# A change to a kernel

A Trainium2 kernel in raw Bass. Each change is traced through the code before it is run; then its result is given, and at the end why.

## The inputs

From the reference program:

~~~python
D_MODEL = 1024
BATCH = 1
SEQ = 1024
DEPTH = 2
DEC_BATCH = 8
DEC_SEQ = 16
PAST_LEN = 256
CHUNK = 64
META = 16
N_HEADS = 16
HEAD_DIM = 64
N_KV_A = 2
WINDOW = 128
WIN_CHUNKS = WINDOW // CHUNK
N_KV_B = 1
N_IDX_HEADS = 8
IDX_DIM = 64
TOPK_MAX = 256
Q_BLOCK = 128
D_FF = 2816
CONV_W = 3
NUM_BUCKETS = 32
MAX_DISTANCE = 128
EPS = 1e-6
N_A = (DEPTH + 1) // 2
N_B = DEPTH // 2
QKV_A = (N_HEADS + 2 * N_KV_A) * HEAD_DIM
QKV_B = (N_HEADS + 2 * N_KV_B) * HEAD_DIM
IN_B = QKV_B + N_IDX_HEADS * IDX_DIM + IDX_DIM + N_IDX_HEADS
SPLIT_B = (N_HEADS * HEAD_DIM, (N_HEADS + N_KV_B) * HEAD_DIM, QKV_B,
           QKV_B + N_IDX_HEADS * IDX_DIM, QKV_B + N_IDX_HEADS * IDX_DIM + IDX_DIM)
kernel_name = "hybrid_swa_sink_dsa_convffn_stream_step"
_drawn_inputs = setup_inputs
def setup_inputs(seed: int = 0) -> dict:
    key = jax.random.key(seed)
    ks = jax.random.split(key, 32)
    f32 = jnp.float32
    nbuf = min(WINDOW, PAST_LEN)
    def nrm(k, shape, scale=1.0):
        return jax.random.normal(k, shape, f32) * scale
    return {
        "x_prompt": nrm(ks[0], (BATCH, SEQ, D_MODEL)),
        "x_sample": nrm(ks[1], (DEC_BATCH, DEC_SEQ, D_MODEL)),
        "cache_meta_k_a": nrm(ks[2], (N_A, DEC_BATCH, META, N_KV_A, HEAD_DIM)),
        "cache_meta_v_a": nrm(ks[3], (N_A, DEC_BATCH, META, N_KV_A, HEAD_DIM)),
        "cache_win_k_a": nrm(ks[4], (N_A, DEC_BATCH, nbuf, N_KV_A, HEAD_DIM)),
        "cache_win_v_a": nrm(ks[5], (N_A, DEC_BATCH, nbuf, N_KV_A, HEAD_DIM)),
        "cache_meta_k_b": nrm(ks[6], (N_B, DEC_BATCH, META, N_KV_B, HEAD_DIM)),
        "cache_meta_v_b": nrm(ks[7], (N_B, DEC_BATCH, META, N_KV_B, HEAD_DIM)),
        "cache_k_b": nrm(ks[8], (N_B, DEC_BATCH, PAST_LEN, N_KV_B, HEAD_DIM)),
        "cache_v_b": nrm(ks[9], (N_B, DEC_BATCH, PAST_LEN, N_KV_B, HEAD_DIM)),
        "cache_kidx_b": nrm(ks[10], (N_B, DEC_BATCH, PAST_LEN, IDX_DIM)),
        "state_conv": nrm(ks[11], (DEPTH, DEC_BATCH, CONV_W - 1, D_FF)),
        "meta_tokens": nrm(ks[12], (META, D_MODEL)),
        "rpe_table": nrm(ks[13], (NUM_BUCKETS, N_HEADS), 0.5),
        "g_attn": 1.0 + nrm(ks[14], (DEPTH, D_MODEL), 0.01),
        "g_ffn": 1.0 + nrm(ks[15], (DEPTH, D_MODEL), 0.01),
        "g_final": 1.0 + nrm(ks[16], (D_MODEL,), 0.01),
        "w_qkv_a": nrm(ks[17], (N_A, D_MODEL, QKV_A), D_MODEL ** -0.5),
        "sinks_a": nrm(ks[18], (N_A, N_HEADS), 0.5),
        "w_o_a": nrm(ks[19], (N_A, N_HEADS * HEAD_DIM, D_MODEL), (N_HEADS * HEAD_DIM) ** -0.5),
        "w_in_b": nrm(ks[20], (N_B, D_MODEL, IN_B), D_MODEL ** -0.5),
        "w_o_b": nrm(ks[21], (N_B, N_HEADS * HEAD_DIM, D_MODEL), (N_HEADS * HEAD_DIM) ** -0.5),
        "w_gate": nrm(ks[22], (DEPTH, D_MODEL, D_FF), D_MODEL ** -0.5),
        "w_up": nrm(ks[23], (DEPTH, D_MODEL, D_FF), D_MODEL ** -0.5),
        "conv_w": nrm(ks[24], (DEPTH, CONV_W, D_FF), CONV_W ** -0.5),
        "conv_b": nrm(ks[25], (DEPTH, D_FF), 0.01),
        "w_down": nrm(ks[26], (DEPTH, D_FF, D_MODEL), D_FF ** -0.5),
    }
def setup_inputs(seed=0):
    import zlib
    import numpy as np
    out = dict(_drawn_inputs(seed))
    spreads = {}
    factors = {'g_attn': 2.943, 'g_ffn': 2.876, 'g_final': 5.714, 'sinks_a': 7.798, 'conv_b': 3.336}
    for name, (base, spread) in spreads.items():
        noise = np.random.default_rng([zlib.crc32(name.encode()), seed]).standard_normal(out[name].shape)
        drawn = base * np.exp(spread * noise) if base else spread * noise
        out[name] = __import__('jax').numpy.asarray(drawn.astype(out[name].dtype))
    for name, factor in factors.items():
        out[name] = (out[name] * factor).astype(out[name].dtype)
    return out
~~~

## The kernel

This version passes the check below. Parts that the changes do not touch are left out, as marked.

~~~python
from contextlib import ExitStack
import numpy as np
import concourse.bass as bass
from concourse import mybir
F32 = mybir.dt.float32
F32R = mybir.dt.float32r
I32 = mybir.dt.int32
I16 = mybir.dt.int16
U16 = mybir.dt.uint16
BF16 = mybir.dt.bfloat16
ALU = mybir.AluOpType
ACT = mybir.ActivationFunctionType
P = 128
D_MODEL = 1024
SEQ = 1024
META = 16
DEC_BATCH = 8
# ... lines 18 to 21 left out
HEADS = 16
HD = 64
# ... lines 24 to 32 left out
BIG = 1e30
# ... lines 34 to 36 left out
MAIN = META + SEQ
# ... lines 38 to 40 left out
QT = SEQ // P
GA = 2 + MAIN + DEC_BATCH * (2 + DEC_SEQ)
BAND = 2 * P
FLEN = 384
SUB = DEC_BATCH * (2 + DEC_SEQ)
CW = META + BAND
# ... lines 47 to 78 left out
def build(nc, a, out):
    with ExitStack() as ctx:
        def sem(name):
            return ctx.enter_context(nc.semaphore(name))
# ... lines 83 to 103 left out
        ident = sb("ident", [P, P])
# ... lines 105 to 112 left out
        sinkn = sb("sink_neg", [P, HEADS])
        small = sb("small", [P, 64])
        rs_f = sb("final_scale", [P, 9])
        kth_c = sb("kth", [P, 4, 7])
        row15 = small[:, 0:HEADS]
# ... lines 118 to 125 stand in the diff
            sc_off[t] = off
            off += META + P * (t + 1)
        SCW = off
        hreg = region(
            FULL,
# ... lines 131 to 164 left out
        XH, XL = x12["xh"], x12["xl"]
        first = XL[:, :, META + 512:META + 512 + 288].bitcast(F32)
# ... lines 167 to 176 left out
        q, OH = x3["q"], x3["oh"]
# ... lines 178 to 201 left out
        tb = [psum(f"ps_tr{i}", [P, 512]) for i in range(2)]
# ... lines 203 to 278 left out
        def cols(t):
            return slice(META + P * t, META + P * (t + 1))
# ... lines 281 to 290 left out
        def plan(units, g0):
            steps, g = [], g0
            for n in range(len(units) + 3):
# ... lines 294 to 300 left out
                if 1 <= n <= len(units):
                    blocks = units[n - 1]["blocks"]
# ... lines 303 to 333 left out
        def units_b():
            us = []
            for b in [-1] + list(range(DEC_BATCH)):
                for p in range(2):
# ... lines 338 to 342 left out
                    else:
                        u["blocks"], u["w"] = [(0, 32), (32, P), (160, P)], 288
# ... lines 345 to 358 left out
        NP = QT * HEADS // 2
        LAG = 2
        def key_tiles(layer, t):
            return list(range(max(t - 1, 0), t + 1)) if layer == 0 else list(range(t + 1))
        def value_groups(layer, base):
            groups, load = [], {"dve": 0.0, "act": 0.0}
# ... lines 365 to 382 stand in the diff
        NV = [0, len(VG[0]), len(VG[0]) + len(VG[1])]
        def of_pair(layer, n):
            return [g for g in VG[layer] if g["n"] == n]
        def groups_to(layer, n):
            return NV[layer] + sum(g["n"] <= n for g in VG[layer])
        def thirds(gs):
            a, b = (len(gs) + 2) // 3, (2 * len(gs) + 2) // 3
            return gs[:a], gs[a:b], gs[b:]
        def finished(layer, j):
            g = VG[layer][j - 2 - NV[layer]] if j - 2 >= NV[layer] else None
            return g["n"] if g and g["last"] else None
        def out_bank(layer, n):
            return po if n % 2 == 0 or (layer and n >= 52) else near
        def pt_slot(layer, j):
            if layer == 0:
                k = j % 6
                return x12["pta"][:, k, :] if k < 3 else x4["pta_v"][:, k - 3, :] if k < 5 else x4["pta_s"][:]
            k = (j - NV[1]) % 7
            return hreg["ptb_a"][:, k, :] if k < 2 else hreg["ptb_b"][:, k - 2, :] if k < 5 else x4["ptb_x"][:, k - 5, :]
        SLOTS = (6, 7)
        def xcol(layer, t, r, i):
            if layer == 0:
                return (1 + 288 * r + P * (i - t + 1)) if t else (129 + 160 * r)
            if r == 0:
                return P * i
            near0 = P * (t + 1) + 2 * META
            if t == 0:
                return near0
            return near0 + P * (i - t + 1) if i >= t - 1 else near0 + BAND + P * i
        def meta_col(layer, t):
            return 257 if layer == 0 else P * (t + 1)
        def x_of(layer, n):
            if layer == 0:
                return x12["xa"][:, n % 3, :]
            return x12["xb"][:, n % 3, :] if n % 3 < 2 else x4["xb2"][:]
# ... lines 418 to 421 left out
        def x_keys(layer, t, r):
            a, b = x_span(layer, t, r)
            return (a, b) if layer else (a + (r == 0), b - (r == 1))
        def stat(k, n, r=None):
            o = 6 * k + 2 * (n % 3)
            return rreg["stats"][:, o:o + 2] if r is None else rreg["stats"][:, o + r:o + r + 1]
# ... lines 428 to 481 left out
        ctx_out = sem("conv_context_stores")
        p_sc = sem("pair_scores_done")
        p_far = sem("pair_far_min_done")
        p_meta = sem("pair_meta_min_done")
# ... lines 486 to 497 stand in the diff
        vbd_in = sem("meta_values_in")
        kbd_done = sem("meta_keys_done")
        mn = sb("row_min", [P, 4])
        rsum = sb("row_sum", [P, 4])
        rinv = sb("row_sum_inv", [P, 4])
# ... lines 503 to 526 left out
        def take_probs(eng, copy, s, units, pt, who, unit0):
            n = s["n"]
            for i, (g, i0, blocks) in enumerate(s["t"]):
# ... lines 530 to 532 left out
                eng.wait_ge(pe_tr, g + 1)
                if n >= 3:
                    eng.wait_ge(s_pv, unit0 + n - 2)
                bank, dst = tb[g % 2], pt(n - 1)
                if blocks[0][1] < P:
                    rows = blocks[0][1]
                    ins = copy(dst[0:rows, i0 * P:(i0 + 1) * P], bank[0:rows, 0:P])
                    if len(blocks) > 1:
                        ins = copy(dst[:, (i0 + 1) * P:(i0 + len(blocks)) * P], bank[:, P:len(blocks) * P])
                else:
                    ins = copy(dst[:, i0 * P:(i0 + len(blocks)) * P], bank[:, 0:len(blocks) * P])
                ins.then_inc(tr_out[g % 2], 1)
# ... lines 545 to 553 left out
        def pre_take_a(eng, copy, g, b, n, is_dve=False):
            if is_dve != (g % 2 == 0):
                return
            eng.wait_ge(pe_tr, g + 1)
            if b >= 2:
                eng.wait_ge(s_scores, 2 * (b - 2) + 4)
            copy(x4["kts_a"][:, b % 2, :], tb[g % 2][:, 0:320]).then_inc(tr_out[g % 2], 1)
        def wait_at(eng, s, value, per, i):
            if i is None:
                eng.wait_ge(s, value)
            else:
                eng.wait_ge(s, value + per * i)
# ... lines 566 to 584 left out
        def ffn_dve(dve, l, j0):
            F0 = l * FT
            ga, gb = x4["ga"], x4["gb"]
            gs = ga[:, 2 + MAIN:GA].rearrange("p (b w) -> p b w", b=DEC_BATCH)
# ... lines 589 to 593 left out
            def gate_take(F, u, j, i):
# ... lines 595 to 602 left out
                dve.tensor_tensor(gs[:, :, 2:], src[:, 2, MAIN - 2 * CH:MAIN - 2 * CH + SAMPLE]
                                  .rearrange("p (b t) -> p b t", b=DEC_BATCH), Rs, ALU.mult).then_inc(evac[j % 2], 1)
            def tap_first(F, u, j, i):
                cc, fs = convc[u], at_f(F, i)
                wait_at(dve, cc_done, 2 * F + 1, 4, i)
                dve.tensor_copy(gs[:, :, 0:2], cc[:, 0:16].rearrange("p (b w) -> p b w", b=DEC_BATCH)).then_inc(cc_done, 1)
# ... lines 609 to 612 left out
                dve.tensor_scalar(x4["ac"][:, 0:GA - 2], ga[:, 0:GA - 2], cc[:, 16:17], cc[:, 19:20],
                                  ALU.mult, ALU.add).then_inc(conv_step, 1)
            def tap_next(F, u, w, i):
                cc, ac = convc[u], x4["ac"][:, 0:GA - 2]
                wait_at(dve, conv_step, 3 * F + w, 6, i)
                dve.scalar_tensor_tensor(ac, ga[:, w:w + GA - 2], cc[:, 16 + w:17 + w], ac, ALU.mult, ALU.add).then_inc(conv_step, 1)
# ... lines 619 to 623 left out
            def up(F, u, j, i):
                wait_at(dve, gul_done, F, 2, i)
                wait_at(dve, mm_done, j + 1, 12, i)
                dve.tensor_tensor(c3(gb[:]), pse(j), c3(R[:]), ALU.mult).then_inc(evac[j % 2], 1)
# ... lines 628 to 633 left out
                dve.tensor_tensor(gv, gv, acs, ALU.mult).then_inc(prod_done, 1)
                wait_at(dve, guh_done, F + 1, 2, i)
                dve.tensor_tensor(x3["gu_lo"][:, u, :], gb[:], x3["gu_hi"][:, u, :].bitcast(F32),
                                  ALU.subtract).then_inc(gul_done, 1)
# ... lines 638 to 658 left out
        def take_ctx(eng, copy, g0, who):
            for gi in range(6):
# ... lines 661 to 664 left out
                eng.wait_ge(pe_tr, g + 1)
                copy(x3["ctx_rows"][:, 4 * gi * P:4 * gi * P + n], tb[g % 2][0:18, 0:n]).then_inc(tr_out[g % 2], 1)
# ... lines 667 to 716 left out
        def pre_take_b(eng, copy, g, b, n, is_dve=False):
            if is_dve != (g % 2 == 0):
                return
            eng.wait_ge(pe_tr, g + 1)
            if b >= 2:
                eng.wait_ge(s_scores, NU_A + 2 * (b - 2) + 4)
            copy(x4["kts_b"][:, b % 2, 0:272], tb[g % 2][:, 0:272]).then_inc(tr_out[g % 2], 1)
        block = ctx.enter_context(nc.Block())
        @block.sync
        def _(sp):
# ... lines 727 to 754 left out
            def store_ctx(l, g0):
                sp.wait_ge(tr_out[0], (g0 + 7) // 2)
                sp.wait_ge(tr_out[1], (g0 + 6) // 2)
                rows = x3["ctx_rows"]
                sp.dma_start(out[11][l, 0], rows[0:2, :]).then_inc(ctx_out, 16)
                sp.dma_start(out[17][l].rearrange("b w f -> (b w) f"), rows[2:18, :]).then_inc(ctx_out, 16)
            sp.dma_start(ident[:], a["c_ident"]).then_inc(ident_in, 16)
# ... lines 762 to 791 left out
            sp.dma_start(bias_dram.rearrange("h p f -> h p f"), x4["brow"][:].unsqueeze(1).to_broadcast([HEADS, P, FLEN])).then_inc(bias_out, 16)
# ... lines 793 to 850 left out
            for b in range(DEC_BATCH):
                r = slice(DEC_SEQ * b, DEC_SEQ * (b + 1))
                sp.dma_start(wk[b, keep:, :], x12["ktok"][r, 1, :]).then_inc(stores, 16)
                sp.dma_start(wv[b, keep:, :], rreg["vsam"][r, :]).then_inc(stores, 16)
# ... lines 855 to 950 left out
                tensor=bias_dram.tensor, offset=127, ap=[[FLEN - 1, P], [S, HEADS], [1, BAND]])).then_inc(bb_in, 16)
            sp.wait_ge(vbd_zero, 2)
            for r in range(2):
                sp.dma_start(rreg["vbd"][16 * r:16 * r + 16, 0, HD * r:HD * (r + 1)], kvtok[0:META, 9, HD:]).then_inc(vbd_in, 16)
            for b in range(3, DEC_BATCH):
                load_stream(b)
            for c in range(C_WOB + 3, C_FFB):
                if c == C_WOB + 5:
                    sp.wait_ge(p_pv, NV[2])
                    for m in range(KT):
                        sp.dma_start(h[:, m, :], park_dram[:, m * T:(m + 1) * T]).then_inc(back[m], 16)
                load_w(c)
            load_ffn(1, C_FFB)
            sp.wait_ge(mm_done, J_FIN - KT)
            gf = a["g_final"]
            sp.dma_start(x12["gfin"][:], bass.AP(tensor=gf.tensor, offset=0, ap=[[0, P], [1, D_MODEL]])).then_inc(gf_in, 16)
# ... lines 967 to 975 left out
        def _(pool):
            def split(c, n=P, waits=None):
# ... lines 978 to 982 left out
                pool.tensor_tensor(wlo[c % 3][:, :, 0:n], raw[c % 2][:, :, 0:n],
                                   whi[c % 3][:, :, 0:n].bitcast(F32), ALU.subtract).then_inc(w_split, 1)
# ... lines 985 to 992 left out
            def split_ffn(c0, m):
# ... lines 994 to 997 left out
                with pool.Fori(0, FT // 2 - 1) as i:
                    for k in range(6):
# ... lines 1000 to 1009 left out
                        pool.tensor_tensor(wlo[c % 3][:], raw[c % 2][:], whi[c % 3][:].bitcast(F32),
                                           ALU.subtract).then_inc(w_split, 1)
                for c in range(c0 + 64, c0 + 66):
                    split(c)
            def stage_rows(b, base, n):
# ... lines 1015 to 1020 left out
                rows = rreg["q_rows"][:, (b + 2) % 2, :]
# ... lines 1022 to 1027 left out
                for p in range(2):
                    i_rows = 2 * (b + 1) + p + (2 * (DEC_BATCH + 1) if base else 0)
                    if i_rows:
                        pool.wait_ge(s_qrows, i_rows)
                    r = slice(64 * p, 64 * p + 64)
                    if base:
                        pool.tensor_copy(rows[r, P * p:P * (p + 1)].rearrange("p (k t) -> p k t", k=KT), q[r, :, c]).then_inc(s_qrows, 1)
# ... lines 1035 to 1047 stand in the diff
                if n >= 3:
                    pool.wait_ge(p_tr, groups_to(0, n - 3))
                c0, step = (0, 545) if t else (128, 289)
                pool.tensor_copy(x12["xa"][:, n % 3, c0:c0 + step + 1:step], sinkn[:, 2 * pr:2 * pr + 2]).then_inc(p_sink, 1)
            def add_masks(n):
                t, pr = divmod(n, 8)
                comb = x12["comb"][:, n % 2, :]
                two = x12["bb"][:, 2 * pr:2 * pr + 2, :]
                if n >= 2:
                    pool.wait_ge(p_min, 2 * (NP + n - 2) + 2)
# ... lines 1058 to 1068 left out
                pool.tensor_tensor(dst, bias, mask.unsqueeze(1).to_broadcast([P, 2, mask.shape[1]]), ALU.add).then_inc(p_comb, 1)
# ... lines 1070 to 1075 left out
            pool.wait_ge(s_srow, 2)
            pool.wait_ge(s_zero, 1)
            for n, u in enumerate(UA):
                if u["kind"] == "stream" and u["g"] == 0:
                    stage_rows(u["b"], 0, n)
# ... lines 1081 to 1091 stand in the diff
                pool.wait_ge(evac[j % 2], j // 2 + 1)
                dst = x4["kt2"][:] if i == 5 else q[:, i - 6, :]
                pool.tensor_tensor(dst, dst, R[:], ALU.mult).then_inc(p_scaled, 1)
            for i, (kind, c0, n) in enumerate(proj_b):
                if i == 1:
# ... lines 1097 to 1104 left out
            pool.wait_ge(s_zero, 2)
            for n in range(NU_B):
                if n % 2 == 0:
                    stage_rows(UB[n]["b"], 1, n)
            pool.wait_ge(s_qrows, 4 * (DEC_BATCH + 1))
# ... lines 1110 to 1120 stand in the diff
        def _(pe):
            def tr_free(g):
                if g >= 2:
                    pe.wait_ge(tr_out[g % 2], g // 2)
            def gemm(c, j, x_hi, x_lo, n=P, gate=None):
# ... lines 1126 to 1129 left out
                for k in range(KT):
                    if gate is not None:
                        pe.wait_ge(xl_done, gate + k + 1)
                    for w, x in ((wh, x_hi), (wh, x_lo), (wl, x_hi)):
                        for m in range(NCH):
                            mm = pe.matmul(ps[j % 2][0:n, m, 0:CH], w[:, k, 0:n], x[:, k, m * CH:(m + 1) * CH],
                                           start=(k == 0 and w is wh and x is x_hi), stop=(k == KT - 1 and w is wl))
# ... lines 1137 to 1196 left out
            def attention(units, steps, scores, values):
                n_units = len(units)
                for s in steps:
# ... lines 1200 to 1205 left out
                    if s["ot"] is not None:
                        pr = units[n - 3]["pairs_before"]
                        tr_free(s["ot"])
                        pe.wait_ge(s_oout, scores["pair0"] + pr + 1)
                        pe.transpose(tb[s["ot"] % 2][:, 0:P], scores["op"][:, pr % 2, :], ident[:]).then_inc(pe_tr, 1)
                    if 2 <= n < n_units + 2:
# ... lines 1212 to 1214 left out
                        if u["first"] and scores["pair0"] + u["pairs_before"] >= 1:
                            pe.wait_ge(s_oout, scores["pair0"] + u["pairs_before"])
                        values(n - 2, u)
                    for g, i0, blocks in s["t"]:
# ... lines 1219 to 1221 left out
                        x = scores["x"](n - 1)
                        for i, (c, rows) in enumerate(blocks):
                            mm = pe.transpose(tb[g % 2][0:rows, i * P:(i + 1) * P], x[:, c:c + rows], ident[:])
                        mm.then_inc(pe_tr, 1)
            def prompt(layer, scores, values, meta_values, n_vbd):
# ... lines 1227 to 1239 stand in the diff
                    m = NP * layer + n
                    pe.wait_ge(p_ev[j % 2], j // 2 + 1)
# ... lines 1242 to 1256 stand in the diff
                    mm.then_inc(p_pv, 1)
                for n in range(NP + LAG):
# ... lines 1259 to 1268 stand in the diff
            pe.wait_ge(gains_in, 48)
            for k in range(KT):
                mm = pe.transpose(tb[0][:, k * 5:(k + 1) * 5], x3["grow"][:, k * P:(k + 1) * P], ident[0:5, 0:5])
            mm.then_inc(pe_tr, 1)
            for g in range(1, G_X):
                tt, kk = divmod(g - 1, 2)
# ... lines 1275 to 1277 left out
                for i in range(4):
                    k = 4 * kk + i
                    if tt < 9:
                        mm = pe.transpose(tb[g % 2][:, i * P:(i + 1) * P], x12["x_in"][:, tt, k * P:(k + 1) * P], ident[:])
                    else:
                        mm = pe.transpose(tb[g % 2][:, i * META:(i + 1) * META], x12["m_in"][:, k * P:(k + 1) * P], ident[0:META, 0:META])
                mm.then_inc(pe_tr, 1)
            def constants():
# ... lines 1286 to 1294 left out
                pe.matmul(tb[g % 2][0:HEADS, 0:FLEN], x3["tab"][:], x3["bsel"][:], start=True, stop=True).then_inc(pe_tr, 1)
# ... lines 1296 to 1315 left out
            pe.transpose(tb[g % 2][:, P:2 * P], x4["vf"][:, MAIN:MAIN + SAMPLE], ident[:]).then_inc(pe_tr, 1)
# ... lines 1317 to 1339 left out
            def pair_scores_a(n):
                t, pr = divmod(n, 8)
# ... lines 1342 to 1344 left out
                nw = BAND if t else P
# ... lines 1346 to 1379 left out
            pe.wait_ge(p_out, NP)
# ... lines 1381 to 1491 left out
            def pair_scores_b(n):
                t, pr = divmod(n, 8)
# ... lines 1494 to 1496 left out
                nw = BAND if t else P
# ... lines 1498 to 1502 left out
                if t < 3:
                    if n >= 2:
                        pe.wait_ge(p_min, 2 * (NP + n - 2) + 2)
                    if F:
                        far_part(0, F)
                else:
                    pe.wait_ge(p_min, 2 * (NP + n - 2) + 2)
# ... lines 1510 to 1514 left out
                    pe.wait_ge(p_min, 2 * (NP + n - 1) + 2)
                    if F > 512:
                        far_part(512, F)
                for r in range(2):
                    o_w = o + META * (r == 1 and t < 7)
                    mm = pe.matmul(far[r][:, o_w:o_w + nw], lhs[r], keys[r][:, META + F:META + F + nw], start=True, stop=True)
                if t < 7:
                    for r, o_m in ((0, o + nw), (1, o)):
# ... lines 1523 to 1529 stand in the diff
            def values_b(n, u):
                pt = x12["pts_b"][:, n % 2, :]
                b = u["b"]
                if b >= 0:
# ... lines 1534 to 1537 left out
                for i, ((_, rows), v) in enumerate(zip(u["blocks"], vs)):
                    mm = pe.matmul(o, pt[0:rows, i * P:(i + 1) * P], v, start=(i == 0), stop=(i == len(vs) - 1))
# ... lines 1540 to 1546 left out
            attention(UB, PLAN_B, {"pre": pre_b, "stream": stream_b, "op": rreg["opa"],
# ... lines 1548 to 1554 left out
            pe.wait_ge(p_out, 2 * NP)
# ... lines 1556 to 1567 left out
            for gi in range(18):
# ... lines 1569 to 1572 left out
                for i in range(4):
                    mm = pe.transpose(tb[g % 2][:, P * i:P * (i + 1)], h[:, 4 * kk + i, c], ident[:])
                mm.then_inc(pe_tr, 1)
        def take_rows(eng, copy, g):
            eng.wait_ge(pe_tr, g + 1)
            bank = tb[g % 2]
            if g == 0:
                src, dst = bank[:, 0:40].rearrange("p (k n) -> p k n", k=KT), gT[:]
            elif g < G_X:
                tt, kk = divmod(g - 1, 2)
                if tt < 9:
                    c = cols(tt) if tt < 8 else slice(MAIN, MAIN + SAMPLE)
                    src, dst = bank[:, :].rearrange("p (k n) -> p k n", k=4), h[:, 4 * kk:4 * kk + 4, c]
                else:
                    src = bank[:, 0:4 * META].rearrange("p (k n) -> p k n", k=4)
                    dst = h[:, 4 * kk:4 * kk + 4, 0:META]
            elif g < G_X + 2:
                src, dst = bank[:, 0:20 * FT].rearrange("p (f n) -> p f n", f=FT), convT[:, g - G_X]
            else:
                src, dst = bank[0:HEADS, 0:FLEN], x4["brow"][:]
            copy(dst, src).then_inc(tr_out[g % 2], 1)
        def take_pair_probs(eng, copy, layer, g):
            j, bank, slot = g["j"], tb[g["j"] % 2], pt_slot(layer, g["j"])
# ... lines 1596 to 1607 stand in the diff
            bank = tb[g % 2]
            if i < 2:
                ins = copy(x12["vtok"][:, 4 * i:4 * i + 4, :], bank[:, :].rearrange("p (k n) -> p k n", k=4))
            elif i == 2:
                copy(x12["vmeta"][:], bank[0:META, 0:P])
                ins = copy(rreg["vsam"][:], bank[:, P:2 * P])
            else:
                copy(x12["ktok"][:, 0:2, :], bank[:, 0:2 * P].rearrange("p (k n) -> p k n", k=2))
                ins = copy(x12["ktok"][0:META, 2, :], bank[0:META, 2 * P:3 * P])
            ins.then_inc(tr_out[g % 2], 1)
        @block.scalar
        def _(act):
            def copy(dst, src, scale=1.0):
                return act.activation(dst, src, ACT.Copy, scale=scale)
            def norm(m, j_prev):
# ... lines 1623 to 1634 left out
                for i in range(NCH if m < 4 else 0):
                    act.wait_ge(ss_done, 3 * m + i + 1)
                    act.activation(R[:, i * CH:(i + 1) * CH], tb[i % 2][:, 0:CH], ACT.Sqrt, bias=eps[:, 0:1]).then_inc(ss_out, 1)
            def attention(units, steps, x_of, w_of, op, out_lo, pt, pt_w, unit0, pair0, pre):
                nu = len(units)
                for s in steps:
# ... lines 1641 to 1643 left out
                    if s["ot"] is not None:
                        g, u = s["ot"], units[n - 3]
                        act.wait_ge(pe_tr, g + 1)
                        bank = tb[g % 2]
                        for p in range(2):
                            dst, src = stream_out(OH, u, p, bank)
                            if src is not None:
                                ins = copy(dst, src)
                        ins.then_inc(s_ohi, 1)
                    if n < nu:
# ... lines 1654 to 1657 left out
                        x = x_of(n)[:, 0:w_of(u)]
                        act.activation(x, x, ACT.Exp, bias=mn[:, n % 4:n % 4 + 1], scale=-1.0,
                                       accum_out=rsum[:, n % 4:n % 4 + 1]).then_inc(s_exp, 1)
                    if 2 <= n < nu + 2 and units[n - 2]["last"]:
                        u = units[n - 2]
                        pr = u["pairs_before"]
                        act.wait_ge(s_pv, unit0 + n - 1)
                        act.wait_ge(s_rinv, unit0 + n - 1)
                        i = (n - 2) % 4
                        copy(op[:, pr % 2, :].rearrange("p (a d) -> p a d", a=2),
# ... lines 1668 to 1683 stand in the diff
                    if layer == 0 and r == 0:
                        act.wait_ge(p_sink, n + 1)
                    a, b = x_span(layer, n // 8, r)
                    x = x_of(layer, n)[:, a:b]
                    act.activation(x, x, ACT.Exp, bias=stat(0, n, r), scale=-1.0, accum_out=stat(1, n, r)).then_inc(p_exp, 1)
                for n in range(NP + LAG):
                    parts = thirds(of_pair(layer, n - LAG)) if n >= LAG else ([], [], [])
                    part(parts[0])
                    if n < NP:
                        probs(n, 0)
                    part(parts[1])
# ... lines 1695 to 1702 stand in the diff
            act.wait_ge(tr_out[1], G_X // 2)
            act.wait_ge(dve_setup, 3)
            norm(0, 0)
            for g in range(G_X, G_LOAD):
                take_rows(act, copy, g)
# ... lines 1708 to 1711 left out
            attention(UA, PLAN_A, lambda n: x12["xs_a"][:, n % 3, :], lambda u: u["w"] + 1, rreg["opa"], XL,
# ... lines 1713 to 1728 left out
            def take_cached(b):
# ... lines 1730 to 1733 left out
                copy(x3["kit_s"][:, b % 2, :], tb[g % 2][:, 0:PAST]).then_inc(tr_out[g % 2], 1)
# ... lines 1735 to 1755 left out
            def take_kv_b(g):
# ... lines 1757 to 1759 left out
                copy(hreg["kvtok"][:, k:k + m, :], tb[g % 2][:, 0:P * m].rearrange("p (k n) -> p k n", k=m)).then_inc(tr_out[g % 2], 1)
# ... lines 1761 to 1781 left out
        def _(dve):
            def copy(dst, src):
                return dve.tensor_copy(dst, src)
            def low_part(m, k):
                dve.wait_ge(xh_done, 8 * m + k + 1)
                g = gT[:, k, NORM_G[m]:NORM_G[m] + 1]
                dve.scalar_tensor_tensor(XL[:, k, :], h[:, k, :], g, XH[:, k, :].bitcast(F32),
                                         ALU.mult, ALU.subtract).then_inc(xl_done, 1)
# ... lines 1790 to 1816 left out
            def attention(units, steps, reduce_unit, out_lo, pt, unit0, pair0, pre, between=None):
                nu = len(units)
                for s in steps:
# ... lines 1820 to 1827 left out
                    if 1 <= n <= nu:
                        i = (n - 1) % 4
                        dve.wait_ge(s_exp, unit0 + n)
                        if n >= 5:
                            dve.wait_ge(s_oout, pair0 + units[n - 5]["pairs_before"] + (1 if units[n - 5]["last"] else 0))
                        dve.reciprocal(rinv[:, i:i + 1], rsum[:, i:i + 1]).then_inc(s_rinv, 1)
                    if s["ot"] is not None:
                        g, u = s["ot"], units[n - 3]
                        dve.wait_ge(s_ohi, pair0 + u["pairs_before"] + 1)
                        bank = tb[g % 2]
                        for p in range(2):
                            dst, src = stream_out(out_lo, u, p, bank)
                            hi, _ = stream_out(OH, u, p, bank)
                            if src is not None:
                                ins = dve.tensor_tensor(dst, src, hi.bitcast(F32), ALU.subtract)
                        ins.then_inc(tr_out[g % 2], 1)
                    take_probs(dve, copy, s, units, pt, "dve", unit0)
                    if between is not None:
# ... lines 1846 to 1855 stand in the diff
                            take_pair_probs(dve, copy, layer, g)
                        if finished(layer, g["j"]) is not None:
                            finish(finished(layer, g["j"]))
                for n in range(NP + LAG):
                    parts = thirds(of_pair(layer, n - LAG)) if n >= LAG else ([], [], [])
                    if n < NP:
                        if n >= 3:
                            dve.wait_ge(p_tr, groups_to(layer, n - 3))
# ... lines 1864 to 1867 left out
                    part(parts[0])
                    if 1 <= n <= NP:
                        dve.wait_ge(p_exp, 2 * (NP * layer + n))
                        dve.reciprocal(stat(2, n - 1), stat(1, n - 1)).then_inc(p_rinv, 1)
                    if n < NP and layer == 1:
                        reduce_near(n, 0)
                    part(parts[1])
                    if n < NP:
# ... lines 1876 to 1891 left out
            dve.tensor_tensor(sinkn[:], row15, sinkn[:], ALU.subtract).then_inc(s_srow, 1)
            dve.tensor_tensor(srow[:, :, 2], srow[:, :, 1], srow[:, :, 0], ALU.subtract).then_inc(s_srow, 1)
            for i, (kind, c0, _) in enumerate(proj_a):
# ... lines 1895 to 1897 left out
                if kind == "k":
                    dve.tensor_tensor(c3(x4["kt0"][0:64, :]), src[0:64], c3(R[0:64, :]), ALU.mult)
                    ins = dve.tensor_tensor(c3(x4["kt1"][64:128, :]), src[64:128], c3(R[64:128, :]), ALU.mult)
                elif kind == "v":
                    ins = dve.tensor_tensor(c3(x4["vf"][:]), src, c3(R[:]), ALU.mult)
                else:
                    ins = dve.scalar_tensor_tensor(c3(q[:, c0 // P, :]), src, -HD ** -0.5, c3(R[:]), ALU.mult, ALU.mult)
                ins.then_inc(evac[j % 2], 1)
# ... lines 1906 to 1912 left out
            dve.memset(rreg["vbd"][:], 0.0).then_inc(vbd_zero, 1)
            dve.memset(rreg["q_rows"][:], 0.0).then_inc(s_zero, 1)
            ca = x12["ca"]
            dve.memset(x4["sbias_a"][:, :, 0:META], 0.0).then_inc(ca_done, 1)
            dve.memset(OH[:, :, T - 2:T].bitcast(F32), 0.0).then_inc(pad_done, 1)
            dve.wait_ge(ca_done, 1)
            dve.wait_ge(sb_in, 16 * 32)
            def mask_window():
                dve.wait_ge(ca_in, 80)
                dve.memset(ca[:, :, BAND:BAND + 2 * META], 0.0).then_inc(ca_done, 1)
                dve.memset(first[0:64, :, 64:P], BIG).then_inc(ca_done, 1)
                dve.memset(first[0:64, :, CW - P + META + 64:288], BIG).then_inc(ca_done, 1)
# ... lines 1925 to 1935 left out
            def reduce_pair_a(n, r):
                t, pr = divmod(n, 8)
# ... lines 1938 to 1943 left out
                dve.tensor_tensor_reduce(x_of(0, n)[:, a:b], far[r][:, o:o + w], bias, 1.0,
                                         sinkn[:, 2 * pr + r:2 * pr + r + 1], ALU.add, ALU.min, stat(0, n, r)).then_inc(p_min, 1)
# ... lines 1946 to 1953 left out
            dve.tensor_tensor(c3(x4["kit"][0:72, :]), pse(J_PB)[0:72], c3(R[0:72, :]), ALU.mult).then_inc(evac[J_PB % 2], 1)
            dve.wait_ge(parked, 16)
            dve.wait_ge(ctx_out, 32)
            def take_qi(i):
# ... lines 1958 to 1965 left out
                dve.tensor_tensor(c3(dst[:]), pse(j), c3(R[:]), ALU.mult).then_inc(evac[j % 2], 1)
# ... lines 1967 to 1970 left out
            for par in range(2):
# ... lines 1972 to 1976 left out
                dve.tensor_scalar(kitok[:, 5 * par:5 * par + n, HD:], src[:, :, HD:], wi_scale, None, ALU.mult).then_inc(tr_out[g % 2], 1)
            dve.memset(x4["kit"][64:128, :], 0.0).then_inc(ki_zero, 1)
            take_qi(1)
            def add_scores(n):
# ... lines 1981 to 1985 left out
                if hd == 0:
                    dve.tensor_scalar(dst, src, w, None, ALU.mult).then_inc(ix_acc, 1)
                else:
                    dve.wait_ge(ix_acc, n - 5)
                    dve.scalar_tensor_tensor(dst, src, w, dst, ALU.mult, ALU.add).then_inc(ix_acc, 1)
# ... lines 1991 to 1999 left out
            for b in range(DEC_BATCH):
# ... lines 2001 to 2003 left out
                dve.tensor_scalar(x, x, x3["wi_rows"][:, b:b + 1], None, ALU.mult).then_inc(ix_acc, 1)
# ... lines 2005 to 2011 left out
            def done(ins):
                ins.then_inc(srch, 1)
# ... lines 2014 to 2030 left out
            for c in range(6):
                ins = dve.memset(inadm[c], -BIG)
# ... lines 2033 to 2045 left out
            def flip(fill):
                for c in range(7):
                    x = search_cols(c)
                    ins = dve.tensor_scalar(x, x, sign[:, c:c + 1], None, ALU.mult)
                done(ins)
                for c in range(6):
                    ins = dve.memset(inadm[c], fill)
                done(ins)
            def bits(view, kind, top, rounds, unroll):
                for k in range(unroll + 1):
                    ins = dve.memset(bv[:, k:k + 1], 2.0 ** (top - k))
# ... lines 2057 to 2059 left out
                with dve.Fori(0, rounds) as i:
                    for j in range(unroll):
                        wait_at(dve, cand_new, CAND[kind] + j, unroll, i)
                        dve.tensor_scalar(above, candm, bv[:, j + 1:j + 2], None, ALU.subtract).then_inc(srch, 1)
# ... lines 2064 to 2066 left out
                        dve.scalar_tensor_tensor(candm, pred, bv[:, j:j + 1], above, ALU.mult, ALU.add).then_inc(cand_new, 1)
                    wait_at(dve, cand_new, CAND[kind] + unroll, unroll, i)
                    dve.tensor_scalar(bv, bv, 2.0 ** -unroll, None, ALU.mult).then_inc(srch, 1)
# ... lines 2070 to 2076 left out
            for c in range(7):
                ins = dve.scalar_tensor_tensor(low_kept(c), high_half(c), high[:, c:c + 1], low_half(c), ALU.is_equal, ALU.mult)
# ... lines 2079 to 2093 left out
            def mask_step(c, k, start):
# ... lines 2095 to 2099 left out
                if k == 0:
                    dve.tensor_scalar(x, x, sign[:, c:c + 1], None, ALU.mult).then_inc(srch, 1)
# ... lines 2102 to 2108 left out
                elif k == 3:
                    dve.tensor_scalar(A, x, t1, None, ALU.is_equal)
                    dve.tensor_tensor(n1, K_[:, c:c + 1], cnt[:, c:c + 1], ALU.subtract).then_inc(srch, 1)
                elif k == 4:
                    dve.tensor_tensor_scan(B, A, A, 0.0, ALU.add, ALU.bypass).then_inc(srch, 1)
                elif k == 5:
                    dve.scalar_tensor_tensor(A, B, n1, A, ALU.is_le, ALU.mult).then_inc(srch, 1)
                elif k == 6:
                    dve.scalar_tensor_tensor(A, x, t1, A, ALU.is_gt, ALU.add).then_inc(srch, 1)
                elif k == 7:
                    dve.tensor_scalar(x, A, -BIG, BIG, ALU.mult, ALU.add).then_inc(srch, 1)
# ... lines 2120 to 2130 left out
            dve.memset(rreg["vbd"][:], 0.0).then_inc(vbd_zero, 1)
            dve.memset(rreg["kbd"][:], 0.0).then_inc(kbd_done, 1)
            dve.memset(rreg["q_rows"][:], 0.0).then_inc(s_zero, 1)
# ... lines 2134 to 2136 left out
                dve.tensor_copy(rreg["kbd"][HD * r:HD * (r + 1), META * r:META * (r + 1)],
                                x4["kt2"][HD * r:HD * (r + 1), 0:META]).then_inc(kbd_done, 1)
            dve.memset(OH[:, :, T - 2:T].bitcast(F32), 0.0).then_inc(pad_done, 1)
# ... lines 2140 to 2148 left out
            def reduce_far_b(n, r):
# ... lines 2150 to 2158 left out
                dve.tensor_tensor_reduce(x_of(1, n)[:, x0:x0 + F], far[r][:, f0:f0 + F], mask_b(t)[:, META:META + F],
                                         1.0, BIG, ALU.add, ALU.min, stat(3, n, r)).then_inc(p_far, 1)
            def reduce_near_b(n, r):
# ... lines 2162 to 2170 left out
                c0, nw = (CW * r, CW) if t else (P + 144 * r, 144)
                x0 = far_keys(t) if r == 0 else w
                if t == 7:
                    x_m, x_w = (x0 + BAND, x0) if r == 0 else (x0, x0 + META)
                    c_m, c_w = (c0 + BAND, c0) if r == 0 else (c0, c0 + META)
                    dve.tensor_tensor_reduce(x[:, x_m:x_m + META], near[:, META * r:META * (r + 1)], comb[:, c_m:c_m + META],
                                             1.0, init, ALU.add, ALU.min, stat(3, n, r)).then_inc(p_meta, 1)
                    dve.wait_ge(p_meta, 2 * (n - 56) + r + 1)
                    x0, c0, nw = x_w, c_w, BAND
                dve.tensor_tensor_reduce(x[:, x0:x0 + nw], far[r][:, o:o + nw], comb[:, c0:c0 + nw],
                                         1.0, init, ALU.add, ALU.min, stat(0, n, r)).then_inc(p_min, 1)
# ... lines 2182 to 2195 left out
            for gi in range(18):
# ... lines 2197 to 2199 left out
                dve.scalar_tensor_tensor(x12["yt"][:, tt, 512 * kk:512 * (kk + 1)], tb[g % 2][:], rs_f[:, tt:tt + 1],
                                         x12["gfin"][:, 512 * kk:512 * (kk + 1)], ALU.mult, ALU.mult).then_inc(tr_out[g % 2], 1)
# ... lines 2202 to 2225 left out
~~~

## The check

Each version is built for the chip and then run in the instruction-level simulator with its race detector on. The run must end, and the outputs must be finite and agree with the reference within bounds. A version can fail by a data race, a semaphore race, a deadlock, NaN or inf, wrong values, a read of memory that it has not written, or a refusal by the build. The simulator fills memory that was never written with NaN and refuses most reads of bytes that still belong to an earlier tile.

## Change 1, to the kernel above

~~~diff
--- before.py
+++ after.py
@@ -118,8 +118,8 @@
         FULL = KT * T * 4
         rreg = region(4 * T + 56, [("rms_scale", [P, T], F32)],
                       [("q_rows", [P, 2, 2 * P], F32), ("opa", [P, 2, P], F32),
-                       ("vsam", [P, P], F32), ("vbd", [32, 2, P], F32), ("stats", [P, 24], F32)],
-                      [("skip_rows", [P, 2, 2 * P], F32), ("skip_opa", [P, 2, P], F32), ("kbd", [P, 32], F32)])
+                       ("vsam", [P, P], F32), ("vbd", [P, 2, P], F32), ("stats", [P, 24], F32)],
+                      [("skip_rows", [P, 2, 2 * P], F32), ("o_scaled", [P, 2, P], F32), ("kbd", [P, 32], F32)])
         R = rreg["rms_scale"]
         sc_off, off = {}, 0
         for t in range(2, QT):
@@ -365,18 +365,16 @@
             for n in range(NP):
                 t = n // 8
                 w = (272 if t else 144) if layer == 0 else width_b(t)
-                load["dve"] += 2 * (w + 230) + 450 + (layer and t >= 2) * 460 + (layer and t < 4) * 500
-                load["act"] += 2 * (0.85 * w + 470) + 275
-                blocks = [(r, i) for i in key_tiles(layer, t) for r in range(2)] + ["meta"]
+                load["dve"] += 2 * (w + 300) + 450 + (layer and t >= 2) * 460
+                load["act"] += 2 * (0.85 * w + 470)
+                blocks = [(r, i) for i in key_tiles(layer, t) for r in range(2)] + ["meta", "rinv"]
                 for b0 in range(0, len(blocks), 4):
                     part = blocks[b0:b0 + 4]
-                    nw = sum(b != "meta" for b in part)
-                    cost = {"dve": (170 + 135 * nw) * (nw > 0) + 260 * ("meta" in part),
-                            "act": (180 + 106 * nw) * (nw > 0) + 280 * ("meta" in part)}
+                    cost = {"dve": 165 + 132 * len(part), "act": 180 + 105 * len(part)}
                     who = min(cost, key=lambda e: load[e] + cost[e])
                     load[who] += cost[who]
                     groups.append({"n": n, "t": t, "blocks": part, "who": who, "j": base + len(groups),
-                                   "first": b0 == 0, "last": "meta" in part})
+                                   "first": b0 == 0, "last": "rinv" in part})
             return groups
         VG = [value_groups(0, 0)]
         VG.append(value_groups(1, len(VG[0])))
@@ -486,12 +484,12 @@
         p_min = sem("pair_row_min_done")
         p_exp = sem("pair_probs_done")
         p_rinv = sem("pair_row_sum_inverse_done")
-        p_norm = sem("pair_probs_scaled")
         p_tr = sem("pair_probs_transposed")
         p_ev = [sem("pair_probs_out0"), sem("pair_probs_out1")]
         p_pv = sem("pair_values_done")
         p_ohi = sem("pair_output_hi_done")
         p_out = sem("pair_output_lo_done")
+        p_mul = sem("pair_output_scaled")
         p_sink = sem("pair_sinks_set")
         p_comb = sem("pair_bias_plus_mask_done")
         vbd_zero = sem("meta_values_zeroed")
@@ -1035,13 +1033,14 @@
                     else:
                         pool.tensor_copy(rows.rearrange("p (g a k t) -> p g a k t", g=KV_A, a=2, t=DEC_SEQ)[r, :, p],
                                                q[r, :, c].rearrange("p (g k) t -> p g k t", g=KV_A)).then_inc(s_qrows, 1)
-            def norm_pair(layer, n):
-                t, m = n // 8, NP * layer + n
-                pool.wait_ge(p_rinv, m + 1)
-                for r in range(2):
-                    a, b = x_keys(layer, t, r)
-                    x = x_of(layer, n)[:, a:b]
-                    pool.tensor_scalar(x, x, stat(2, n, r), None, ALU.mult).then_inc(p_norm, 1)
+            def split_output(layer, n):
+                t, pr = divmod(n, 8)
+                m = NP * layer + n
+                o = rreg["o_scaled"][:, n % 2, :]
+                pool.wait_ge(p_mul, m + 1)
+                pool.tensor_copy(OH[:, pr, cols(t)], o).then_inc(p_ohi, 1)
+                pool.wait_ge(p_ohi, m + 1)
+                pool.tensor_tensor(XL[:, pr, cols(t)], o, OH[:, pr, cols(t)].bitcast(F32), ALU.subtract).then_inc(p_out, 1)
             def set_sinks(n):
                 t, pr = divmod(n, 8)
                 pool.wait_ge(p_sc, 1)
@@ -1081,11 +1080,11 @@
                     pool.wait_ge(s_qrows, 2 * (u["b"] + 2))
                 pool.wait_ge(pe_tr, UA[n - 3]["t_end"]) if n >= 3 else pool.wait_ge(mm_done, J_WOA)
                 pool.tensor_copy(x12["xs_a"][:, n % 3, 0:1], srow[:, u["g"], 2:3]).then_inc(s_sink, 1)
-            for n in range(NP + 1):
+            for n in range(NP + LAG + 1):
                 if n < NP:
                     set_sinks(n)
-                if n >= 1:
-                    norm_pair(0, n - 1)
+                if n >= LAG + 1:
+                    split_output(0, n - LAG - 1)
             split_ffn(C_FFA, 1)
             def scale_rows(i):
                 j = J_PB + i
@@ -1110,11 +1109,11 @@
             pool.wait_ge(bb_in, 16)
             pool.wait_ge(masks, 8)
             add_masks(0)
-            for n in range(NP + 1):
+            for n in range(NP + LAG + 1):
                 if n + 1 < NP:
                     add_masks(n + 1)
-                if n >= 1:
-                    norm_pair(1, n - 1)
+                if n >= LAG + 1:
+                    split_output(1, n - LAG - 1)
             split_ffn(C_FFB, 3)
             add_squares(4)
         @block.tensor
@@ -1227,13 +1226,19 @@
                 def transposes(g):
                     j, n, t = g["j"], g["n"], g["t"]
                     if g["first"]:
-                        pe.wait_ge(p_norm, 2 * (NP * layer + n) + 2)
+                        pe.wait_ge(p_exp, 2 * (NP * layer + n) + 2)
                     if j >= 2:
                         pe.wait_ge(p_ev[j % 2], j // 2)
                     x = x_of(layer, n)
                     for i, b in enumerate(g["blocks"]):
-                        c, rows = (meta_col(layer, t), 2 * META) if b == "meta" else (xcol(layer, t, *b), P)
-                        mm = pe.transpose(tb[j % 2][0:rows, P * i:P * (i + 1)], x[:, c:c + rows], ident[:])
+                        if b == "rinv":
+                            pe.wait_ge(p_rinv, NP * layer + n + 1)
+                            for r in range(2):
+                                mm = pe.matmul(tb[j % 2][HD * r:HD * (r + 1), P * i:P * (i + 1)],
+                                               stat(2, n, r).to_broadcast([P, HD]), ident[:], start=True, stop=True)
+                        else:
+                            c = meta_col(layer, t) if b == "meta" else xcol(layer, t, *b)
+                            mm = pe.transpose(tb[j % 2][:, P * i:P * (i + 1)], x[:, c:c + P], ident[:])
                     mm.then_inc(p_tr, 1)
                 def products(g):
                     j, n = g["j"], g["n"]
@@ -1242,15 +1247,15 @@
                     if g["first"]:
                         single = layer and n >= 52
                         if m >= 2 or single:
-                            pe.wait_ge(p_out, m if single else m - 1)
+                            pe.wait_ge(p_mul, m if single else m - 1)
                     bank, slot, tiles = out_bank(layer, n), pt_slot(layer, j), key_tiles(layer, g["t"])
                     for i, b in enumerate(g["blocks"]):
                         p = slot[:, P * i:P * (i + 1)]
                         if b == "meta":
                             if n == 0:
                                 pe.wait_ge(vbd_in, n_vbd)
-                            mm = pe.matmul(bank[:, 0:P], meta_values(n % 8), p[0:2 * META, :], start=False, stop=True)
-                        else:
+                            mm = pe.matmul(bank[:, 0:P], meta_values(n % 8), p, start=False, stop=True)
+                        elif b != "rinv":
                             r, tile = b
                             mm = pe.matmul(bank[HD * r:HD * (r + 1), 0:P], values(n % 8, tile), p,
                                            start=(tile == tiles[0]), stop=False)
@@ -1259,10 +1264,13 @@
                     if n < NP:
                         scores(n)
                     if n >= LAG:
-                        for g in of_pair(layer, n - LAG):
-                            transposes(g)
-                            if g["j"] - 2 >= NV[layer]:
-                                products(VG[layer][g["j"] - 2 - NV[layer]])
+                        gs = of_pair(layer, n - LAG)
+                        for i in range(0, len(gs), 2):
+                            for g in gs[i:i + 2]:
+                                transposes(g)
+                            for g in gs[i:i + 2]:
+                                if g["j"] - 2 >= NV[layer]:
+                                    products(VG[layer][g["j"] - 2 - NV[layer]])
                 for g in VG[layer][-2:]:
                     products(g)
             pe.wait_ge(ident_in, 16)
@@ -1523,7 +1531,7 @@
                         mm = pe.matmul(far[r][:, o_m:o_m + META], lhs[r], keys[r][:, 0:META], start=True, stop=True)
                 else:
                     if n == 56:
-                        pe.wait_ge(p_out, NP + 52)
+                        pe.wait_ge(p_mul, NP + 52)
                         pe.wait_ge(kbd_done, 3)
                     mm = pe.matmul(near[:, 0:2 * META], q[:, pr, cols(t)], rreg["kbd"][:], start=True, stop=True)
                 mm.then_inc(p_sc, 1)
@@ -1596,12 +1604,11 @@
             eng.wait_ge(p_tr, j + 1)
             if j - SLOTS[layer] >= NV[layer]:
                 eng.wait_ge(p_pv, j - SLOTS[layer] + 1)
-            nw = sum(b != "meta" for b in g["blocks"])
-            if nw:
-                ins = copy(slot[:, 0:P * nw], bank[:, 0:P * nw])
-            if g["last"]:
-                ins = copy(slot[0:2 * META, P * nw:P * (nw + 1)], bank[0:2 * META, P * nw:P * (nw + 1)])
-            ins.then_inc(p_ev[j % 2], 1)
+            old = VG[layer][j - SLOTS[layer] - NV[layer]] if j - SLOTS[layer] >= NV[layer] else None
+            if old and old["last"]:
+                eng.wait_ge(p_mul, NP * layer + old["n"] + 1)
+            w = P * len(g["blocks"])
+            copy(slot[:, 0:w], bank[:, 0:w]).then_inc(p_ev[j % 2], 1)
         def take_kv_a(eng, copy, g):
             eng.wait_ge(pe_tr, g + 1)
             i = g - G_KV_A
@@ -1668,16 +1675,10 @@
                              po[:, 0:HD].unsqueeze(1).to_broadcast([P, 2, HD]), rinv[:, i:i + 1]).then_inc(s_oout, 1)
                     take_probs(act, copy, s, units, pt, "act", unit0)
             def prompt(layer):
-                def finish(n):
-                    t, pr = divmod(n, 8)
-                    act.wait_ge(p_pv, groups_to(layer, n))
-                    copy(OH[:, pr, cols(t)], out_bank(layer, n)[:, 0:P]).then_inc(p_ohi, 1)
                 def part(gs):
                     for g in gs:
                         if g["who"] == "act":
                             take_pair_probs(act, copy, layer, g)
-                        if finished(layer, g["j"]) is not None:
-                            finish(finished(layer, g["j"]))
                 def probs(n, r):
                     m = NP * layer + n
                     act.wait_ge(p_min, 2 * m + r + 1)
@@ -1695,8 +1696,6 @@
                     if n < NP:
                         probs(n, 1)
                     part(parts[2])
-                for n in sorted({g["n"] for g in VG[layer][-2:] if g["last"]}):
-                    finish(n)
             for g in range(1, G_X, 2):
                 take_rows(act, copy, g)
             act.wait_ge(tr_out[0], (G_X + 1) // 2)
@@ -1846,10 +1845,14 @@
                         between(n)
             def prompt(layer, reduce_far, reduce_near, between=None):
                 def finish(n):
-                    t, pr = divmod(n, 8)
-                    dve.wait_ge(p_ohi, NP * layer + n + 1)
-                    dve.tensor_tensor(XL[:, pr, cols(t)], out_bank(layer, n)[:, 0:P],
-                                      OH[:, pr, cols(t)].bitcast(F32), ALU.subtract).then_inc(p_out, 1)
+                    m = NP * layer + n
+                    g = of_pair(layer, n)[-1]
+                    i = len(g["blocks"]) - 1
+                    dve.wait_ge(p_pv, g["j"] + 1)
+                    if m >= 2:
+                        dve.wait_ge(p_out, m - 1)
+                    dve.tensor_tensor(rreg["o_scaled"][:, n % 2, :], out_bank(layer, n)[:, 0:P],
+                                      pt_slot(layer, g["j"])[:, P * i:P * (i + 1)], ALU.mult).then_inc(p_mul, 1)
                 def part(gs):
                     for g in gs:
                         if g["who"] == "dve":
~~~

### Trace

1. Hunks in order.
   - `vbd` goes from 32 to P partitions, and `o_scaled` takes `opa`'s bytes in `rreg`.
   - `value_groups` adds a "rinv" block, has new costs, and ends a pair on "rinv".
   - `p_norm` goes, `p_mul` comes.
   - Pool's `norm_pair` becomes `split_output`, and its loops run to NP + LAG.
   - PE `transposes` waits on `p_exp`, makes a rinv tile by matmul, and takes 128 columns for meta.
   - `products` and the n == 56 branch wait on `p_mul`. PE walks groups in twos.
   - `take_pair_probs` makes one full copy and may wait on `p_mul`.
   - ACT's `finish` goes. DVE's `finish` multiplies the out bank by a slot into `o_scaled`.

2. Space and overlap in `rreg`. `q_rows` takes 2048 bytes, `opa` 1024, `vsam` 512, `vbd` 1024, `stats` 96. The free size of `vbd` is unchanged. `o_scaled` covers 2048..3072, and `kbd` stays at 3072. Could ACT's `opa` writes of the second stream attention meet a late Pool read of `o_scaled`? PE has `pe.wait_ge(p_out, NP)` between them, and Pool's last read carries that increment. Ordered.

3. Meta columns. Layer 0, t ≥ 1: 257..385 holds 32 meta columns and then head 1 keys from 289. At t = 0, head 1 runs 289..417, which also covers it. Layer 1, t = 7: 1024..1152, with head 1 window keys from 1056. At t = 0: 128..256, with keys from 160. All of these are exponentials, complete at `p_exp` 2·(NP·layer+n)+2. `vbd` rows 32..127 are zero from `dve.memset(rreg["vbd"][:], 0.0)`, so the extra rows add 0. The `meta_values` argument is not printed.

4. The rinv tile. The output is the sum over k of rinv[k]·ident[k, q], which is rinv[q] on 64 partitions per head. `start=True` clears bits, not data, so tiles beside it in the bank keep their values (the Trainium skill's PSUM page). Block counts are even (4, 6, ... 18), so meta and rinv always share the last group, at most 512 columns. `finish` reads index len-1, which is rinv.

5. Reuse of `stat(2)`. DVE iteration k writes pair k-1 over pair k-4. It has waited for `p_tr` of `groups_to(layer, k-3)`; at k = 64 iteration 63's wait covers pair 60. PE waited for `p_rinv`, so the earlier reciprocal is ordered too.

6. Deadlock by the new order? For n = 52, t = 6, groups a..a+3: T(a), T(a+1), P(a-2), P(a-1), T(a+2), T(a+3), P(a), P(a+1). P(a) needs `p_mul` from `finish(51)`, which DVE reaches at group a+1 and which, of these steps, needs only P(a-1). T(a+3) needs copy a+1, taken before that finish. A five-group pair ends with T(a+4), P(a+2); the next pair starts T(b), T(b+1), P(b-2), P(b-1), and DVE's finish at b+1 needs P(b-1). No cycle.

7. Pool. DVE `finish(m)` waits for `p_out` m-1, which is `split_output(m-2)` at Pool iteration m+1. In layer 1 that iteration first runs `add_masks(m+2)`, needing `p_min` of pair m, which DVE finished earlier. The last iteration, 66, splits pair 63. `split_output` touches only SBUF, and its `p_ohi` wait orders the read of `OH`. No stall.

8. Out banks. `products` of m waits for `finish(m-2)`, or m-1 from pair 52. Bank `near` was last used by pair 51, and `p_mul` NP+52 covers it. Nothing else reads these banks now.

9. Slots have a new reader. Formerly only PE read them, so `p_pv` meant a slot was free. Now DVE reads the rinv tile after `p_pv`. `take_pair_probs` gained the `p_mul` wait for reuse within a layer. Which other writers reach those bytes? The printed slots are `hreg["ptb_a"]`, `hreg["ptb_b"]` and `x4["ptb_x"]`. SP refills `h` under:
   `sp.wait_ge(p_pv, NV[2])`
   `sp.dma_start(h[:, m, :], park_dram[:, m * T:(m + 1) * T])`
   `hreg` has size FULL = KT·T·4 bytes, exactly that of `h`, and `h` is parked in DRAM during this phase. The region's list is left out, but the size, the name and the parking show that they are the same bytes.

10. Which slot holds the last rinv? Layer 1 groups per pair for t = 0..7 are 1, 2, 2, 3, 3, 4, 4, 5, sum 24, times 8 pairs = 192. The last group is k = 191 % 7 = 2, which is `hreg["ptb_b"][:, 0, :]`. So `finish(63)` reads `hreg`, not `x4`. It waits for `p_pv` ≥ g["j"]+1 = NV[2], the same value that releases SP. The read starts only after that value is reached, and SP can issue its DMAs at the same moment. The eight transfers cover all of `h`.

11. Is SP held by something else? Its loop has issued only chunks C_WOB+3 and C_WOB+4; the body of `load_w` is left out. With two raw buffers, chunk +4 would need chunk +2 split, which does not require the final output product. No printed wait on `p_mul` or `p_out` stands before the refill. In the old code ACT and DVE finished from PSUM, so `p_pv` was enough. Here nothing printed orders the DMA write with the DVE read of the reciprocals.

12. Weighing. Values, stats, PSUM banks and progress hold on the printed lines. The fault is the SP refill of `h` against DVE's `finish(63)` read of `ptb_b` slot 0, both released by `p_pv` = NV[2]. The race detector should report it whatever the timing. The remaining doubt is the unseen region list and `load_w`. The forecast is a data race at the end of the second prompt attention.

Verdict before the run: it fails with a data race (chance of passing: 12 in 100).

### Result

The version failed with a data race.

~~~text
RaceCondition: Single-core race (core 0)
WRITE(h) without proper synchronization with prior op READ(ptb_b) which is DVE instruction #2241, but this WRITE is only synchronized with DVE instructions through #2240. The current op is SDMA packets on HWDGE queue of SP (qSPDynamicHW) engines 0,1,2,3,4,5,6,7,8,9,10,11,12,13,14,15 (#435 on engine 0).
Prior Instruction I-18562 : DVE TensorTensor wait:S[pair_output_lo_done]>=126 out=[dt.float32@o_scaled_set+128:[[256, 128], [1, 128]]] in=[dt.float32@ps_out_set:[[512, 128], [1, 128]], dt.float32@ptb_b_set+128:[[1536, 128], [1, 128]]] op=AluOpType.mult  update:S[pair_output_scaled]++1
Current Instruction I-582 :  SP DMACopy out=[dt.float32@h_set+7020:[[9360, 128], [1, 1170]]] in=[dt.float32@residual_park_set+7020:[[9360, 128], [1, 1170]]] queue=qSPDynamicHW mode=Copy oob_is_err=True cce_op=AluOpType.bypass single_packet=False ant_dge_precooked=True  update:S[residual_back6]+=16
~~~

## Trying a fix

Step 10 found it. DVE #2241 multiplies `ps_out` by `ptb_b_set+128`, block 1 of the last two-block group, into `o_scaled_set+128` for pair 63. SP's DMA #435 (engine 0), raising `residual_back6`, writes `h` after only `p_pv`. SP must wait for the last `p_mul`.

~~~diff
--- before.py
+++ after.py
@@ -955,5 +955,5 @@
             for c in range(C_WOB + 3, C_FFB):
                 if c == C_WOB + 5:
-                    sp.wait_ge(p_pv, NV[2])
+                    sp.wait_ge(p_mul, 2 * NP)
                     for m in range(KT):
                         sp.dma_start(h[:, m, :], park_dram[:, m * T:(m + 1) * T]).then_inc(back[m], 16)
~~~

The increment of `p_mul` to 2 * NP = 128 comes from `finish(63)` itself, which waited for `p_pv` at NV[2], so SP is ordered after that read and still after the last products. `finish(63)` needs Pool's `p_out` at 126 and nothing that SP loads later on the printed lines, so a deadlock is unlikely. The main risk is a second race or wrong values behind the first message, likely in code left out. Chance of passing: 86 in 100.

The patched version passed the check.

The run confirms the cause: one changed wait ended the race, and the values agreed with the reference. It shows only that the simulator accepts the patched version, which was not run on a chip. The patch cures the fault. It gives up only the overlap of the refill with the last multiply, and the change stays whole.

## Why change 1 failed

The rule is that a wait which frees bytes must be met only after every reader of them has completed: it may count the readers themselves, or an event that is ordered after them. `p_pv` counts PE's products, while the new `finish` reads a slot after them, on DVE. In the kernel before the change, `finish` read only PSUM and `OH`, so PE was the last reader of the slots and `p_pv` covered it.

By the Trainium skill's overview, engines are ordered only by semaphores and unsynchronised access is a real hazard. DVE also waits for Pool's `p_out`, so a chip could scale pair 63 with refilled residual values (not run).

The trace in hindsight. The forecast was right. Steps 9 and 10 decided it, and they hold: `finish(63)` and SP's refill are both released by `p_pv` = NV[2]. Step 8's last sentence is false as written: the printed `reduce_near_b` still reads `near` on DVE for t = 7. Those lines are unchanged, and PE waits for `p_min` before it reuses the bank, so the verdict does not move. Step 9 lists only layer 1's slots; layer 0's are also printed in `pt_slot`.

Step 9 inferred from size, name and parking that `hreg` shares bytes with `h`; the message settles that. Step 11 guessed at `load_w`, whose body is left out; the report shows that no ordering came from it. Step 3 left the `meta_values` argument open; the patched version, which keeps those lines, shows that the simulator accepts it. The trace named no second fault, and the run showed none.

To carry over. When a change gives a buffer a new, later reader on another engine, check every wait that frees those bytes, including overwrites under an overlapping name in another engine's code, and see that it cannot be met before the new reader and the old ones have completed, whether it counts them or something ordered after them.
